# A change to a kernel

A Trainium2 kernel in Tile. Each change is traced through the code before it is run; then its result is given, and at the end why.

## The inputs

From the reference program:

~~~python
D_MODEL = 1024
BATCH = 1
SEQ = 256
DEPTH = 1
DEC_BATCH = 1
DEC_SEQ = 2048
PAST_LEN = 512
GRID_W = 64
N_HEADS = 4
HEAD_DIM = 64
V_DIM = 2 * HEAD_DIM
ATTN_WIDTH = N_HEADS * V_DIM
QK_WIDTH = N_HEADS * 2 * HEAD_DIM
N_FOUR_GROUPS = 4
FOUR_GROUP = 128
FOUR_WIDTH = N_FOUR_GROUPS * FOUR_GROUP
PROJ_WIDTH = 2 * QK_WIDTH + ATTN_WIDTH + FOUR_WIDTH
MIX_WIDTH = ATTN_WIDTH + FOUR_WIDTH
D_FF = 4 * D_MODEL
ROPE_BASE = 10000.0
ROPE_AXIS_DIM = HEAD_DIM // 2
Q_BLOCK = 128
EPS = 1e-6
kernel_name = "hybrid_diffattn_fnet_prefix_dit_step"
_drawn_inputs = setup_inputs
def setup_inputs(seed: int = 0) -> dict:
    key = jax.random.key(seed)
    ks = jax.random.split(key, 24)
    f32 = jnp.float32
    nrm = lambda k, shape, s: (jax.random.normal(k, shape, f32) * s)
    return {
        'x_prompt': nrm(ks[0], (BATCH, SEQ, D_MODEL), 1.0),
        'x_sample': nrm(ks[1], (DEC_BATCH, DEC_SEQ, D_MODEL), 1.0),
        'c': nrm(ks[2], (DEC_BATCH, D_MODEL), 1.0),
        'cache_k': nrm(ks[3], (DEC_BATCH, DEPTH, PAST_LEN, N_HEADS, 2, HEAD_DIM), 1.0),
        'cache_v': nrm(ks[4], (DEC_BATCH, DEPTH, PAST_LEN, N_HEADS, V_DIM), 1.0),
        'c_ctx': nrm(ks[5], (D_MODEL,), 1.0),
        'w_mod': nrm(ks[6], (DEPTH, D_MODEL, 6 * D_MODEL), 0.5 * D_MODEL ** -0.5),
        'b_mod': nrm(ks[7], (DEPTH, 6 * D_MODEL), 0.02),
        'norm1_g': 1.0 + nrm(ks[8], (DEPTH, D_MODEL), 0.02),
        'w_in': nrm(ks[9], (DEPTH, D_MODEL, PROJ_WIDTH), D_MODEL ** -0.5),
        'q_norm_g': 1.0 + nrm(ks[10], (DEPTH, HEAD_DIM), 0.02),
        'k_norm_g': 1.0 + nrm(ks[11], (DEPTH, HEAD_DIM), 0.02),
        'lambda_q1': nrm(ks[12], (DEPTH, HEAD_DIM), 0.1),
        'lambda_k1': nrm(ks[13], (DEPTH, HEAD_DIM), 0.1),
        'lambda_q2': nrm(ks[14], (DEPTH, HEAD_DIM), 0.1),
        'lambda_k2': nrm(ks[15], (DEPTH, HEAD_DIM), 0.1),
        'subln_g': 1.0 + nrm(ks[16], (DEPTH, V_DIM), 0.02),
        'w_four': nrm(ks[17], (DEPTH, N_FOUR_GROUPS, FOUR_GROUP, FOUR_GROUP), FOUR_GROUP ** -0.5),
        'w_out': nrm(ks[18], (DEPTH, MIX_WIDTH, D_MODEL), MIX_WIDTH ** -0.5),
        'norm2_g': 1.0 + nrm(ks[19], (DEPTH, D_MODEL), 0.02),
        'w1': nrm(ks[20], (DEPTH, D_MODEL, D_FF), D_MODEL ** -0.5),
        'w2': nrm(ks[21], (DEPTH, D_FF, D_MODEL), D_FF ** -0.5),
    }
def setup_inputs(seed=0):
    import zlib
    import numpy as np
    out = dict(_drawn_inputs(seed))
    spreads = {}
    factors = {'cache_k': 4.783,
     'cache_v': 4.024,
     'norm1_g': 3.117,
     'q_norm_g': 8.0,
     'k_norm_g': 2.759,
     'lambda_q1': 8.0,
     'lambda_k1': 3.667,
     'lambda_q2': 64.0,
     'lambda_k2': 8.0,
     'subln_g': 23.943,
     'norm2_g': 6.17}
    for name, (base, spread) in spreads.items():
        noise = np.random.default_rng([zlib.crc32(name.encode()), seed]).standard_normal(out[name].shape)
        drawn = base * np.exp(spread * noise) if base else spread * noise
        out[name] = __import__('jax').numpy.asarray(drawn.astype(out[name].dtype))
    for name, factor in factors.items():
        out[name] = (out[name] * factor).astype(out[name].dtype)
    return out
~~~

## The kernel

This version passes the check below. Parts that the changes do not touch are left out, as marked.

~~~python
import functools
import math
from contextlib import ExitStack
import numpy as np
import concourse.bass as bass
import concourse.tile as tile
from concourse import mybir
from concourse.masks import make_identity
F32 = mybir.dt.float32
F32R = mybir.dt.float32r
AF = mybir.ActivationFunctionType
ALU = mybir.AluOpType
# ... lines 13 to 15 left out
P = 128
D = 1024
KD = D // P
NP = 256
# ... lines 20 to 30 left out
def f32(ap):
    return ap.bitcast(F32)
def body(tc, a, out):
    nc = tc.nc
    ctx = ExitStack()
    with ctx:
        const = ctx.enter_context(tc.tile_pool(name="const", bufs=1))
        dram = ctx.enter_context(tc.tile_pool(name="dram", bufs=1, space=DRAM))
        def cst(name, shape, dt=F32):
# ... lines 40 to 51 left out
        xnew = [scratch(f"xnew{i}", [P, D]) for i in range(NT // P)]
# ... lines 53 to 55 left out
        tsum = [scratch(f"tsum{k}", [P, 3, 512]) for k in range(16)]
        sop = [[scratch(f"sd{p}_{b}", [P, 16, 384]) for b in range(3)] for p in range(8)]
# ... lines 58 to 74 left out
        def mm3(ps, lh, ll, rh, rl, first, last):
            nc.tensor.matmul(ps, lh, rh, start=first, stop=False)
            nc.tensor.matmul(ps, lh, rl, start=False, stop=False)
            nc.tensor.matmul(ps, ll, rh, start=False, stop=last)
# ... lines 79 to 152 left out
        FIN = {}
# ... lines 154 to 177 left out
        def gate_load(dst, n, s):
            nc.sync.dma_start(dst, gates[n][s:s + 1, :].partition_broadcast(P).rearrange("p o d -> p (o d)"))
# ... lines 180 to 191 left out
        def norm_scale(xt, dst=None):
            nc.vector.tensor_scalar_mul(xt if dst is None else dst, xt, NRS.pop())
        def norm(pool, xt, nm, dst=None):
            norm_sq(pool, xt, nm)
            norm_scale(xt, dst)
        def mod_T(pool, pps, xn, scale, shift0, s, nm, bufs=1):
# ... lines 198 to 209 left out
        with ExitStack() as c1:
            p1 = c1.enter_context(tc.tile_pool(name="p1", bufs=2))
# ... lines 212 to 220 left out
            X, HH, PJ, RS, QK = {}, {}, {}, {}, {}
# ... lines 222 to 229 left out
                hl = p1.tile([P, KD, P], F32R, tag="hl", name=f"hl{i}")
# ... lines 231 to 383 left out
            with tc.manual_schedule():
                with tc.tile_pool(name="p0r", bufs=3) as rows, tc.tile_pool(name="p0m", bufs=KD - 3, side="right") as more:
# ... lines 386 to 388 left out
                        wm.append((rows if k < 3 else more).tile([P, 2048], F32, tag="row", name=f"wm{k}"))
# ... lines 390 to 398 left out
                    acc = [f32(p1.tile([P, KD, P], F32R, tag=f"h{x}", name=f"macc_{x}")).rearrange("p k t -> p (k t)")[:, 0:768] for x in "hl"]
# ... lines 400 to 418 left out
                with tc.tile_pool(name="p0h", bufs=6, reuse_waits="tile") as halves:
# ... lines 420 to 456 left out
                    HH.update({i: tuple(p1.tile([P, KD, P], F32R, tag=f"h{x}", name=f"h{x}{i}") for x in "hl") for i in range(2)})
# ... lines 458 to 501 left out
                po = c1.enter_context(tc.tile_pool(name="p1o", bufs=2, reuse_waits="tile"))
# ... lines 503 to 551 left out
            with tc.manual_schedule():
# ... lines 553 to 562 left out
                fa = right.enter_context(tc.tile_pool(name="f_a", bufs=2, side="right", reuse_waits="tile"))
                def ft32(pool, tag, nm, bufs):
                    return pool.tile([P, 512], F32, tag=tag, name=nm, bufs=bufs)
                def split(src, nm):
                    hi, lo = (ft32(fa, "src", f"{nm}{x}", 12).bitcast(F32R) for x in "hl")
                    nc.scalar.copy(hi, src)
                    V.tensor_sub(lo, src, f32(hi))
                    return hi, lo
# ... lines 571 to 574 left out
                fa.tile([P, 512], F32, tag="src", name="src_first", bufs=12)
# ... lines 576 to 589 left out
                def s_load(t):
                    if t % 2 == 0:
                        m = fa.tile([P, 2, 512], F32, tag="ss", name=f"ss{t}", bufs=4)
                        SS.extend([m[:, 0, :], m[:, 1, :]])
                    nc.sync.dma_start(SS[t], fsum[t * P:t * P + P])
# ... lines 595 to 633 left out
        with ExitStack() as c2:
# ... lines 635 to 638 left out
            pp = c2.enter_context(tc.tile_pool(name="f_p", bufs=2, space=PSUM, reuse_waits="tile"))
# ... lines 640 to 669 left out
            def pab(nm):
                return pp.tile([P, 512], F32, tag="ab", name=f"pab{nm}", bufs=5)
# ... lines 672 to 723 left out
            REV = {}
            def reverse(n, t):
                d, T = DD[n], n // P // 2
# ... lines 727 to 730 left out
            def even_odd(n, t):
                if (n, t) not in REV:
                    reverse(n, t)
                d, T, ps = DD[n], n // P // 2, REV.pop((n, t))
# ... lines 735 to 762 left out
            with tc.manual_schedule():
# ... lines 764 to 783 left out
                A = [None] * 4
# ... lines 785 to 797 left out
                pend = None
                for g in range(4):
# ... lines 800 to 802 left out
                    B = evac(pa, 1, 512, f"o{g}_1")
# ... lines 804 to 807 left out
                    pend = g, A[g], B
# ... lines 809 to 812 left out
                for n, (ea, ma, eb, mb), w, p in (
# ... lines 814 to 817 left out
                    for g in range(4):
# ... lines 819 to 825 left out
                        last_put, pend = p, (g, nA, nB)
# ... lines 827 to 837 left out
        with ExitStack() as c3_:
            aks = [kv_even.enter_context(tc.tile_pool(name="a_ke", bufs=1, side="right", reuse_waits="tile")),
                   c3_.enter_context(tc.tile_pool(name="a_ko", bufs=1, side="right", reuse_waits="tile"))]
            at = c3_.enter_context(tc.tile_pool(name="a_t", bufs=2, reuse_waits="tile"))
# ... lines 842 to 846 left out
            PCUT = 1024
            @functools.cache
            def PRO():
                return pPO.tile([P, 512], F32, tag="po", name="po")
# ... lines 851 to 878 left out
            class Group:
# ... lines 880 to 895 left out
                def bank(self, nm, tag):
                    if self.edge is not None:
                        self.edge += 1
                        n = self.edge % (7 if self.last or self.drain else 8)
                        if n == 7:
                            return PRO()
                        tag = "pt" if n > 4 else "S"
                    if self.g == 1 and self.edge == 32:
                        self.edge = None
                    return (pS if tag == "S" else pT).tile([P, 512], F32, tag=tag, name=nm)
                def fill(self, j, m, b):
# ... lines 907 to 912 left out
                    S = self.bank(f"S{self.nm}_{j}_{m}_{b}", "S")
# ... lines 914 to 921 left out
                def exp(self, j, m, b):
                    nk, nm = self.hd.nk, f"{self.nm}_{j}"
                    c0 = b * 512
                    S = self.S.pop((j, m, b))
                    w = S.shape[1]
                    if m == 0:
                        if b == 0:
                            self.p0[j] = ap.tile([P, nk], F32, tag="P0", name=f"P0{nm}")
                        dst = self.p0[j][:, c0:c0 + w]
                    else:
# ... lines 932 to 934 left out
                        dst = self.p1[j, x][:, c0 - x * PCUT:c0 - x * PCUT + w]
                    nc.scalar.activation(dst, S, AF.Exp, bias=self.mx[j][:, m, 6:7], accum_out=self.sm[j][:, m, b:b + 1])
                def combine(self, j):
# ... lines 938 to 942 left out
                    for x in range(2):
                        lo, hi = (512 if j and self.last else 0, PCUT)[x], min(nk, (PCUT, 2560)[x])
# ... lines 945 to 964 left out
                def ah(self, kb):
                    full = kb in self.hd.vf
                    t = at.tile([P, 512], F32 if full else F32R, tag="af" if full else "ah", name=f"ah{self.nm}_{kb}", bufs=2 if full else 4)
                    (nc.vector.tensor_copy if self.drain and kb == FULL[0] else nc.scalar.copy)(t, self.pt[kb])
# ... lines 969 to 973 left out
                def mul(self, kb):
                    if self.po is None:
                        self.po = PRO()
                    A = self.A.pop(kb)
                    for t in range(2):
                        c = slice(t * 256, t * 256 + 256)
                        first = self.nmul == 0
                        self.nmul += 1
                        last = self.nmul == self.hd.nkt
# ... lines 983 to 1012 left out
            class Prompt(Group):
                def qload(self):
                    super().qload()
                    self.tl = [at.tile([P, 10], F32, tag="tlp", name=f"tl{self.nm}_{j}") for j in range(2)]
# ... lines 1017 to 1055 left out
            T = TSTEP
            u = T / 5.0
            def load_wout():
# ... lines 1059 to 1061 left out
                ts.append(ak.tile([P, NK[0] // P, 2, P], F32R, tag="V_0", name="wout2").rearrange("p t x e -> p (t x e)"))
# ... lines 1063 to 1076 left out
            for h in range(H):
# ... lines 1078 to 1082 left out
                add(base + 2 * T + 0.71, hp.load_v)
                gp = Prompt(hp, 0)
                G = [base + (AVS + 4 * g) * T for g in range(8)]
                add(G[1] - 3 * T, gp.qload)
                for j in range(2):
                    for m in range(2):
                        for t, fn in ((0.4, gp.scores), (0.85, gp.rowmax), (2.7, gp.exp)):
                            add(G[1 + 2 * j + m] + t * u, fn, j, m)
                    add(G[2 + 2 * j] + 8 * u, gp.combine, j)
                for t, fn, *args in ((0.25, gp.tr, 0), (0.9, gp.ah), (1.4, gp.al), (15.4, gp.mul, 0), (17.0, gp.mul, 1),
                                     (20.85, gp.o3), (39.5, gp.o4), (40.2, gp.o5), (40.6, gp.o6)):
                    add(G[5] + (t - 5 if h == H - 1 and t > 30 else t) * u, fn, *args)
                for g in range(hd.ng):
                    gr = Group(hd, g)
                    add(base - (4 if h or g > 1 else 3) * T + 0.6 * u if base else -3.03 * T, gr.qload)
                    for st in range(4):
                        j, m = divmod(st, 2)
                        t0 = base + st * T
                        for b in range(hd.nbk):
                            add(t0 - T + (0.76 + 0.66 * b) * u, gr.fill, j, m, b)
                            add(t0 - T + (1.26 + 0.66 * b) * u, gr.rowmax, j, m, b)
                            add(t0 + 0.66 * b * u, gr.exp, j, m, b)
                        add(t0 - 0.45 * u, gr.comb, j, m)
                        if m:
                            add(t0 + (4.5 if gr.last and j else 5.9) * u, gr.combine, j)
                            if gr.last and j:
                                add(t0 + T + 5.3 * u, gr.combine_v, j)
                    kbs = list(range(0, hd.nkt, 2))
                    for q in range(4):
                        w = base + (AVS + q) * T
                        if q % 2 == 0:
                            order = [kbs.pop(0) for _ in range(2)]
                            tr_t, ah_t, al_t = [0.7, 2.2], [3.3, 3.8], [4.6, 5.2]
                        else:
                            order = [kbs.pop(0) for _ in range(3)]
                            tr_t, ah_t, al_t = [0.7, 2.2, 3.86], [3.3, 3.8, 4.4], [None, 4.6, 5.2]
                        for n, kb in enumerate(order):
# ... lines 1120 to 1123 left out
                            add(w + T + (3.9 + 0.01 * n) * u, gr.mul, kb)
                            if q == 3 and not n:
                                add(w + 3.95 * u, gr.mul_part, kb)
                    w = base + (AVS + 5) * T + 1.0 * u
                    for t, fn in ((0, gr.o1), (0.4, gr.o2), (0.75 if gr.last else 4.25, gr.o3), (8.5, gr.o4), (9.2, gr.o5), (9.6, gr.o6)):
                        if gr.last and t:
                            LASTO.append(fn)
                        else:
                            add(w + t * u, fn)
                    base += 4 * T
            add(base - 16 * T, load_wout)
            add(base + T + 0.7 * u, mix0_load)
            add(base + (AVS - 1) * T + 2.5 * u, mix0_tr, gr)
            add(base + (AVS - 1) * T + 4.45 * u, mix0_copy)
            with tc.manual_schedule():
                for _, _, fn, args in sorted(ev, key=lambda e: (e[0], e[1])):
                    fn(*args)
        ORDER = (1, 6, 2, 7, 5, 4, 3)
        NF = DFF // P // 2
        w1s = a["w1"][0].rearrange("(k p) f -> p k f", p=P)
        RAW, HR = {}, {}
        def bf(q):
            b, f = divmod(q, NF)
            return b, (NF - 1 - f if b % 2 else f)
        def raw(nm, src):
            t = ms1.tile([P, 512], F32, tag="raw", name=nm, bufs=8)
            nc.sync.dma_start(t.rearrange("p (k f) -> p k f", f=src.shape[-1]) if len(src.shape) == 3 else t, src)
            return t
        def w_load(q):
            RAW[q] = {}
            for n in range(2):
                c0 = n * (DFF // 2) + bf(q)[1] * P
                for m in range(2):
                    nm = f"a{n + 1}{m + 1}"
                    RAW[q][nm] = raw(f"{nm}_{q}", w1s[:, 4 * m:4 * m + 4, c0:c0 + P])
        def hr_load(nm, src):
            t = ms1.tile([P, 4, 384], F32, tag="hr", name=nm, bufs=3)
            nc.sync.dma_start(t, src)
# ... lines 1162 to 1201 stand in the diff
        ITEMS = []
        for q in range(NQ):
            ITEMS += [(q, 1), (q, 6)] + ([(q - 1, 3)] if q else []) + [(q, 2), (q, 7), (q, 5), (q, 4)]
        ITEMS.append((NQ - 1, 3))
        def wset(q):
            return q - 1 if q and q % NF == 0 else q
        WO5, HO, LO, hp = {}, {}, [], {}
        LEFT = {1: "a11", 2: "a12", 3: "s4", 4: "a22", 5: "s1", 6: "s2", 7: "s3"}
        def w_cast(n):
            if n < len(ITEMS):
                q, p = wset(ITEMS[n][0]), ITEMS[n][1]
                if (q, p) not in WO5:
                    WO5[q, p] = op(f"W{q}_{p}")
                    nc.scalar.copy(WO5[q, p][0], RAW[q][LEFT[p]])
                    LO.append((q, p))
        def w_low():
            for q, p in LO:
                hi, lo = WO5[q, p]
                nc.vector.tensor_sub(lo, RAW[q][LEFT[p]], f32(hi))
            LO.clear()
        def h_halves(b, p, x):
            HR[b, p] = []
            for n in range(2):
                t = ms2s.tile([P, 2, 384], F32R, tag=f"s{x}", name=f"hs{b}_{p}_{n}", bufs=2)
                nc.sync.dma_start(f32(t), hop[p][b][:, 2 * n:2 * n + 2, :])
                HR[b, p].append((slice(2 * n, 2 * n + 2), f32(t)))
# ... lines 1228 to 1230 left out
        def h_parts(b, p):
            src = HR.pop((b, p))
            pool = hpa if p in (1, 6) else hp[p]
            hi = pool.tile([P, 4, 384], F32R, tag=f"mhh{p}", name=f"mhh{b}_{p}")
            lo = pool.tile([P, 4, 384], F32R, tag=f"mhl{p}", name=f"mhl{b}_{p}")
            HO[b, p] = hi, lo
            if pool is hpa and not b and p == 6:
                shift(hpa, 192, "b")
            src = src if isinstance(src, list) else [(slice(0, 4), src)]
            def high():
                for c, t in src:
                    nc.scalar.copy(hi[:, c, :], t)
            def rest():
                for c, t in src:
                    nc.vector.tensor_sub(lo[:, c, :], t, f32(hi[:, c, :]))
            return high, rest
        def w_ahead():
            R = RAW[0]
            for n in (1, 2):
                R[f"s{n}"] = f32(ms2s.tile([P, 2, 384], F32R, tag="sl", name=f"wsa{n}", bufs=2)).rearrange("p a b -> p (a b)")[:, 0:512]
# ... lines 1251 to 1254 left out
        def mlp_ahead(part):
            if part == 0:
                h_prep(0, ORDER[0])
            elif part == 3:
# ... lines 1259 to 1265 left out
            elif part == 1:
# ... lines 1267 to 1273 left out
        NTH = NT // P // 2
        seq = [i + s * NTH for i in range(NTH) for s in range(2)]
        LAST = seq[-1]
        fss = cst("fss", [P, 4])
        with c3o, ExitStack() as c4, ExitStack() as c4x, ExitStack() as c4w:
            tm = c4.enter_context(tc.tile_pool(name="o_m", bufs=2, reuse_waits="tile"))
            wl1 = c4.enter_context(tc.tile_pool(name="o_wl", bufs=1, reuse_waits="tile"))
            t4 = c4.enter_context(tc.tile_pool(name="o_t", bufs=2, reuse_waits="tile"))
            shift(t4, 128, "o")
            wh1 = c4.enter_context(tc.tile_pool(name="o_wh", bufs=1, reuse_waits="tile"))
            tg = c4.enter_context(tc.tile_pool(name="o_g", bufs=2, reuse_waits="tile"))
            tx = c4x.enter_context(tc.tile_pool(name="o_x", bufs=2, reuse_waits="tile"))
            wp0 = c4w.enter_context(tc.tile_pool(name="o_w0", bufs=1, reuse_waits="tile"))
            pp = c4.enter_context(tc.tile_pool(name="o_p", bufs=2, space=PSUM, reuse_waits="tile"))
            g1 = [tg.tile([P, D], F32, tag=f"g1_{s}", name=f"g1_{s}", bufs=1) for s in range(2)]
            WO = [[[q.tile([P, 512], F32R, tag=f"wo{x}{hf}_{k}", name=f"wo{x}{hf}_{k}") for k in range(KD)] for x, q in zip("hl", qs)]
                  for hf, qs in ((0, (wp0, wp0)), (1, (wh1, wl1)))]
            M, XT, XN, HT, PS = {}, {}, {}, {}, {}
# ... lines 1292 to 1297 left out
            def x_load(i):
                src = a["x_prompt"][0][i * P:i * P + P] if i < 2 else a["x_sample"][0][i * P - NP:i * P - NP + P]
                if i == LAST:
                    XT[i] = [f32(ms2s.tile([P, 2, 384], F32R, tag="sh", name=f"xo{i}_{hf}", bufs=2)).rearrange("p a b -> p (a b)")[:, 0:512]
                             for hf in range(2)]
                    for hf in range(2):
                        nc.sync.dma_start(XT[i][hf], src[:, hf * 512:hf * 512 + 512])
                else:
                    XT[i] = tx.tile([P, D], F32, tag="x", name=f"xo{i}", bufs=3)
                    nc.sync.dma_start(XT[i], src)
# ... lines 1308 to 1329 left out
            def out_mm(i, hf, k0=0, k1=KD):
                mh, ml = M[i]
                if not k0:
                    PS[i, hf] = pp.tile([P, 512], F32, tag="po", name=f"po4_{i}_{hf}", bufs=3)
                po = PS[i, hf]
# ... lines 1335 to 1351 left out
            def finish(i):
# ... lines 1353 to 1363 left out
                T = [t4.tile([P, 4, P], F32, tag="ht", name=f"ht{n}_{t}", bufs=6) for n in range(4)]
# ... lines 1365 to 1370 left out
            with tc.manual_schedule():
# ... lines 1372 to 1392 left out
                ms1 = ctx.enter_context(tc.tile_pool(name="m_s1", bufs=2, side="right"))
                ms2s = ctx.enter_context(tc.tile_pool(name="m_s2s", bufs=2, side="right", reuse_waits="tile"))
# ... lines 1395 to 1411 left out
                for n, i in enumerate(seq[2:], 2):
# ... lines 1413 to 1418 left out
                    if n == N4 - 1:
                        c4w.close()
                        c4x.close()
                        ms2 = ctx.enter_context(tc.tile_pool(name="m_s2", bufs=2, side="right", reuse_waits="tile"))
# ... lines 1423 to 1444 left out
        with c5r, ExitStack() as c5:
# ... lines 1446 to 1448 left out
            pp = c5.enter_context(tc.tile_pool(name="m_p", bufs=2, space=PSUM, reuse_waits="tile"))
            PSB, U, G = {}, {}, {}
# ... lines 1451 to 1459 left out
                TS[k] = ms1.tile([P, 4, 384], F32, tag="hr", name=f"ts{k}", bufs=3).rearrange("p a b -> p (a b)").rearrange("p (n c) -> p n c", n=3)
# ... lines 1461 to 1467 left out
            def mms(q, p):
                b = q // NF
                bank = {1: "A", 2: "A", 6: "B", 7: "B", 5: "C", 3: "C", 4: "D"}[p]
                first = p in (1, 6, 5, 4)
                if first:
                    PSB[q, bank] = pp.tile([P, 384], F32, tag=f"p{bank}", name=f"p{bank}{q}")
# ... lines 1474 to 1524 left out
            FIN = {}
            def flat(nm):
                return ms1.tile([P, 4, 384], F32, tag="hr", name=nm, bufs=3).rearrange("p a b -> p (a b)")
# ... lines 1528 to 1538 left out
            def fin_T(n):
# ... lines 1540 to 1542 left out
                bank, k0, k1 = (("C", 0, 3), ("D", 3, 6), ("D", 6, 8))[n]
# ... lines 1544 to 1554 left out
            def fin_sums(n):
                b11, b21, b12, b22 = FIN["a"][:, 0], FIN["a"][:, 1], FIN["h"][:, 0:4, :], FIN["h"][:, 4:8, :]
                if n == 0:
                    T = FIN["T"] = flat("tf").rearrange("p (n k t) -> p n k t", n=3, t=P)
                    nc.vector.tensor_sub(T[:, 0], b12, b11)
                    nc.vector.tensor_sub(T[:, 1], b22, T[:, 0])
                else:
                    T = FIN["T"]
                    nc.vector.tensor_sub(b12, b22, b12)
                    nc.vector.tensor_sub(T[:, 2], T[:, 1], b21)
                    FIN["t"] = ((5, T[:, 0]), (6, T[:, 1]), (7, b12), (4, T[:, 2]), (3, b22))
# ... lines 1566 to 1568 left out
            FINISH = {10: (fin_norm, ()), 12: (fin_scale, ()), 13: (fin_T, (0,)), 14: (fin_T, (1,)), 15: (fin_T, (2,)),
# ... lines 1570 to 1572 left out
            with tc.manual_schedule():
                for n, (q, p) in enumerate(ITEMS):
                    b, last = q // NF, q % NF == NF - 1 and q // NF < 2
# ... lines 1576 to 1596 left out
                    fn, args = FINISH.get(n, (None, ()))
                    if fn:
                        fn(*args)
# ... lines 1600 to 1609 left out
                    if nw < NQ and wset(nw) == nw:
                        for x in ({7: (1,), 5: (2,)} if q == 0 else {6: (0, 1), 2: (2,)}).get(p, ()):
# ... lines 1612 to 1616 left out
                    if last:
                        LAG.append((n + 2, b + 1, p))
                    if LAG and LAG[0][0] == n:
                        h_prep(*LAG.pop(0)[1:])
# ... lines 1621 to 1630 left out
                    if q - 1 in TSETS and p == 1:
                        ts_sum(TSETS.index(q - 1))
                    if q - 1 in TSETS and p == 7:
                        k = TSETS.index(q - 1)
                        nc.sync.dma_start(tsum[k], TS.pop(k))
                    if q and p in (2, 7, 5, 4):
                        if p == 2:
                            squares()
                        g_add(q - 1, (2, 7, 5, 4).index(p))
                    if q and p == 6:
                        g_stores(q - 1, 0)
# ... lines 1642 to 1658 stand in the diff
                    g_add(NQ - 1, n)
                g_stores(NQ - 1, 1)
        with ExitStack() as c6:
            wk = own["wk"] = c6.enter_context(tc.tile_pool(name="y_w", bufs=2, reuse_waits="tile"))
# ... lines 1663 to 1766 stand in the diff
    inv = (10000.0 ** (-np.arange(0, 32, 2, dtype=np.float32) / np.float32(32))).astype(np.float32)
    t = np.arange(NS)
    ar = ((t // GRID_W).astype(np.float32)[:, None] * inv).astype(np.float64)
    ac = ((t % GRID_W).astype(np.float32)[:, None] * inv).astype(np.float64)
    cos = np.concatenate([np.cos(ar), np.cos(ar), np.cos(ac), np.cos(ac)], 1)
    sin = np.concatenate([-np.sin(ar), np.sin(ar), -np.sin(ac), np.sin(ac)], 1)
    k["rope"] = np.concatenate([cos, sin], 1)
    def cs(n, p, q):
        ang = 2 * np.pi * ((p[:, None] * q[None, :]) % n) / n
        return np.cos(ang), np.sin(ang)
    def odd(n, rows, scale):
# ... lines 1778 to 1794 left out
_OUTS = [(1, NP, D), (1, NS, D), (NP, 512), (NP, 512)]
def _build(nc, inputs):
# ... lines 1797 to 1801 left out
    for n, v in arrays.items():
        a[n[3:]] = nc.dram_tensor(n, v.shape, mybir.dt.from_np(v.dtype), kind="ExternalInput").ap()
    outs = [nc.dram_tensor(f"out_{i}", s, F32, kind="ExternalOutput").ap() for i, s in enumerate(_OUTS)]
    return arrays, a, outs
def kernel(**inputs):
# ... lines 1807 to 1813 left out
    return (r["out_0"], r["out_1"],
            r["out_2"].reshape(1, 1, NP, 4, 2, 64), r["out_3"].reshape(1, 1, NP, 4, 128))
~~~

## The check

Each version is built for the chip and then run in the instruction-level simulator with its race detector on. The run must end, and the outputs must be finite and agree with the reference within bounds. A version can fail by a data race, a semaphore race, a deadlock, NaN or inf, wrong values, a read of memory that it has not written, or a refusal by the build. The simulator fills memory that was never written with NaN and refuses most reads of bytes that still belong to an earlier tile. Tile gives a tile its slot at its first write; tiles of one tag take their slots in the order in which the code first writes them, while other ready work may be reordered; a deadlock over slots is found when the kernel is built. The race detector takes semaphore waits and drains, with what follows from them, as order. Queue order serves between TensorE's matmuls and transposes, except in the row-tile case below; on another engine it does not order a compute instruction's write after an earlier compute instruction's read, whatever the distance. It also counts as data races, when nothing orders them, two engines on one PSUM bank and 32-partition quadrant, reads included; two matmuls from different row tiles of one tiling mode into one bank and quadrant; and two Pool instructions in which different Q7 cores both read or both write the same 16 partitions, the cores being counted from each operand's start partition. A wait on an engine's compute instruction covers its earlier compute instructions. Most reads of SBUF or PSUM bytes last written under another tensor's name are refused, padding included.

## Change 1, to the kernel above

~~~diff
--- before.py
+++ after.py
@@ -1162,40 +1162,102 @@
             return t
         def h_load(b, p):
             HR[b, p] = hr_load(f"hr{b}_{p}", hop[p][b])
-        OPB, AHEAD = 9, 6
+        OPB = 9
         PO = (1, 2, 6, 7, 5, 3, 4)
         w2s = a["w2"][0].rearrange("(n k p) o -> p n k o", p=P, k=16)
-        TR, TO, SR, SO, own = {}, {}, {}, {}, {}
-        def op(nm, shared=True):
-            if shared:
-                return [ms2.tile([P, 512], F32R, tag=f"op{x}", name=f"op{x}{nm}", bufs=OPB) for x in "hl"]
-            return [own["wk"].tile([P, 512], F32R, tag=f"t{x}", name=f"t{x}{nm}", bufs=16 + AHEAD - OPB) for x in "hl"]
-        def t_load(n):
-            p, k = PO[n // 16], n % 16
-            TR[n] = []
-            for rc in {1: (11,), 2: (21,), 3: (22,), 5: (0,), 7: (1,), 6: (2,), 4: (2, 21)}[p]:
+        own = {}
+        def op(nm):
+            return [ms2.tile([P, 512], F32R, tag=f"op{x}", name=f"op{x}{nm}", bufs=OPB) for x in "hl"]
+        UPS, LSP = 56, 3
+        TA, TB, B1, B2, B4, X12, PT, PS_ = {}, {}, {}, {}, {}, {}, {}, {}
+        def t_src(i, k):
+            src = []
+            for rc in {1: (11,), 2: (21,), 3: (22,), 5: (0,), 7: (1,), 6: (2,), 4: (2, 21)}[PO[i]]:
                 r, c = divmod(rc, 10)
-                src = w2s[:, r - 1, k, (c - 1) * 512:c * 512] if r else tsum[k][:, c]
-                TR[n].append(raw(f"b{rc}_{n}", src))
-        def t_prep(n):
-            src, *more = TR.pop(n)
-            for t in more:
-                nc.vector.tensor_sub(src, src, t)
-            hi, lo = op(f"T{n}", n % (16 + AHEAD) < OPB)
-            nc.scalar.copy(hi, src)
-            nc.vector.tensor_sub(lo, src, f32(hi))
-            TO[n] = hi, lo
-        def s_load(m):
-            i, r = divmod(m, 12)
-            b, c = divmod(r, 4)
-            SR[m] = hr_load(f"sr{m}", sop[PO[i]][b][:, 4 * c:4 * c + 4, :])
-        def s_prep(m):
-            src = SR[m // 2][:, m % 2 * 2:m % 2 * 2 + 2, :]
-            pool, bufs = (ms2s, 2) if m % 3 < 2 else (own["t6"], 1)
-            hi, lo = (pool.tile([P, 2, 384], F32R, tag=f"s{x}", name=f"s{x}{m}", bufs=bufs) for x in "hl")
-            nc.scalar.copy(hi, src)
-            nc.vector.tensor_sub(lo, src, f32(hi))
-            SO[m] = hi, lo
+                src.append(w2s[:, r - 1, k, (c - 1) * 512:c * 512] if r else tsum[k][:, c])
+            return src
+        def t_load(i, k):
+            src, *more = t_src(i, k)
+            if k < 8:
+                t = TA[i, k] = raw(f"ya{i}_{k}", src)
+            else:
+                t = TB[i, k - 8] = own["wk"].tile([P, 512], F32, tag="yb", name=f"yb{i}_{k}", bufs=8)
+                nc.sync.dma_start(t, src)
+            for m in more:
+                d = own["wk"].tile([P, 512], F32, tag="yt", name=f"yt{i}_{k}", bufs=2)
+                nc.sync.dma_start(d, m)
+                nc.vector.tensor_sub(t, t, d)
+        def s_cols(dst, i, k, n, row):
+            S = sop[PO[i]]
+            for lo, hi, b, c in ((0, 384, 0, 0), (384, 512, 1, 0)) if row == 0 else ((0, 256, 1, 128), (256, 512, 2, 0)):
+                nc.sync.dma_start(dst[:, :, lo:hi], S[b][:, k:k + n, c:c + hi - lo])
+        def x11_load(i, m):
+            if m < 3:
+                t = ms1.tile([P, 4, 384], F32, tag="hr", name=f"x11_{i}_{m}", bufs=3).rearrange("p a b -> p (a b)")
+            else:
+                t = own["t6"].tile([P, 1280], F32, tag="x3", name=f"x11_{i}_{m}", bufs=1)
+            v, o = (t[:, c:c + 2 * w].rearrange("p (k t) -> p k t", k=2) for c, w in ((0, 512), (1024, 128)))
+            s_cols(v, i, 2 * m, 2, 0)
+            nc.sync.dma_start(o, sop[PO[i]][2][:, 2 * m:2 * m + 2, 256:384])
+            B1[i, m] = v, o
+        def x2_load(i, m, h):
+            t = own["t6"].tile([P, 2, 512], F32, tag=f"x2{h}", name=f"x2{h}_{i}_{m}", bufs=4)
+            s_cols(t, i, 8 * h + 2 * m, 2, 1)
+            (B4 if h else B2)[i, m] = t
+        def x12_load(i, k, first):
+            n = X12.setdefault("n", 0)
+            X12["n"] = n + 1
+            if n % 5 < 4:
+                t = f32(ms2s.tile([P, 2, 384], F32R, tag="s" + "hl"[n % 5 % 2], name=f"x12_{n}", bufs=2)).rearrange("p a b -> p (a b)")
+            else:
+                t = own["t6"].tile([P, 640], F32, tag="x12", name=f"x12_{n}", bufs=1)
+            s_cols(t[:, 0:512].unsqueeze(1), i, 8 + k, 1, 0)
+            if first:
+                nc.sync.dma_start(t[:, 512:640], sop[PO[i]][2][:, 8 + k, 256:384])
+            X12[i, k] = t
+        def row(B, i, k):
+            return B[i, k // 2][:, k % 2, :]
+        def split(nm, src):
+            hi, lo = op(nm)
+            for n, x in enumerate(src):
+                c = slice(n * x.shape[1], (n + 1) * x.shape[1])
+                nc.scalar.copy(hi[:, c], x)
+                nc.vector.tensor_sub(lo[:, c], x, f32(hi[:, c]))
+            return hi, lo
+        def y_part(i, s, k):
+            t, c = {1: (TA, 1), 3: (TA, 1), 4: (TA, 0), 5: (TB, 0), 6: (TB, 1)}[s]
+            return t[i, k][:, c * 256:c * 256 + 256]
+        def prep(u):
+            i, r = divmod(u, UPS)
+            s, k = divmod(r, 8)
+            nm = f"{i}_{s}_{k}"
+            if s in (0, 2):
+                t = split("t" + nm, [(TB if s else TA)[i, k]])
+            elif k % 2 == 0:
+                hi, lo = split("t" + nm, [y_part(i, s, k + n) for n in range(2)])
+                t = hi[:, 0:256], lo[:, 0:256]
+                PT[u + 1] = hi[:, 256:512], lo[:, 256:512]
+            else:
+                t = PT.pop(u)
+            if s == 0:
+                x, o = (v[:, k % 2, :] for v in B1[i, k // 2])
+            elif s == 2:
+                b = X12.pop((i, k))
+                x, o = b[:, 0:512], b[:, 512:640]
+            else:
+                x, o = (row({1: B2, 3: B2, 5: B4, 6: B2}[s], i, k) if s != 4 else B1[i, k // 2][0][:, k % 2, :]), None
+            sx = split("s" + nm, [x])
+            if o is not None:
+                if u < LSP:
+                    if not u:
+                        PS_["od"] = [ms2s.tile([P, 2, 384], F32R, tag=f"s{z}", name=f"od{z}", bufs=2).rearrange("p a b -> p (a b)") for z in "hl"]
+                    ox = [z[:, u * P:u * P + P] for z in PS_["od"]]
+                else:
+                    ox = [own["t6"].tile([P, P], F32R, tag=f"od{z}", name=f"od{z}{nm}", bufs=4) for z in "hl"]
+                nc.scalar.copy(ox[0], o)
+                nc.vector.tensor_sub(ox[1], o, f32(ox[0]))
+                sx += tuple(ox) if isinstance(sx, tuple) else ox
+            PT["u", u] = t, sx
         LEAD = 4
         NQ = 3 * NF
         TSETS = [b * NF + q for b, q0, w in ((0, 4, 5), (1, 1, 6), (2, 1, 5)) for q in range(q0, q0 + 2 * w, 2)]
@@ -1642,17 +1704,16 @@
                     if q > 1 and p == 1:
                         g_stores(q - 2, 1)
                     if q == NQ - 1 and p == 7:
-                        s_load(0)
-                        for n in range(4):
-                            t_load(n)
-                        s_load(1)
+                        x11_load(0, 0)
+                        for n in range(3):
+                            t_load(0, n)
+                        x11_load(0, 1)
+                        t_load(0, 3)
                     if q == NQ - 1 and p == 4:
-                        t_prep(0)
-                        s_prep(0)
-                        for n in (1, 2):
-                            t_prep(n)
+                        prep(0)
+                        prep(1)
                 squares()
-                s_prep(1)
+                prep(2)
                 g_stores(NQ - 2, 1)
                 g_stores(NQ - 1, 0)
                 for n in range(4):
@@ -1663,104 +1724,204 @@
             t6 = own["t6"] = c6.enter_context(tc.tile_pool(name="y_t", bufs=2, reuse_waits="tile"))
             pp = c6.enter_context(tc.tile_pool(name="y_p", bufs=2, space=PSUM, reuse_waits="tile"))
             g2 = [wk.tile([P, D], F32, tag=f"g2_{s}", name=f"g2_{s}", bufs=1) for s in range(2)]
-            UU, U3, X, ST = {}, {}, {}, []
-            def target(p, t):
-                return {2: (t, 0), 5: (t + NTH, 1), 3: (t, 1), 4: (t + NTH, 0)}.get(p)
-            def x_load(i, b):
-                for j in range(3):
-                    tg = target(PO[i], 3 * b + j)
-                    if tg:
-                        X[j] = t6.tile([P, 512], F32, tag="x", name=f"x{i}_{b}_{j}", bufs=4)
-                        nc.sync.dma_start(X[j], xnew[tg[0]][:, tg[1] * 512:tg[1] * 512 + 512])
-            def y_post(i, b, j, ps):
-                p, t = PO[i], 3 * b + j
+            NB = ("11", "12", "21", "22")
+            UU, U3 = ({x: t6.tile([P, 4, 256], F32, tag=f"{n}{x}", name=f"{n}{x}", bufs=1) for x in NB} for n in ("uu", "u3"))
+            for n, D_ in (("uu", UU), ("u3", U3)):
+                D_["o"] = t6.tile([P, 512], F32, tag=f"{n}o", name=f"{n}o", bufs=1)
+            L2, X, DST = {}, {}, {}
+            def at2(nm, i):
+                return t6.tile([P, 4, 256], F32, tag=nm, name=f"{nm}{i}", bufs=1)
+            def flat2(t):
+                return t.rearrange("p t c -> p (t c)")
+            def places(i, x):
+                p = PO[i]
+                up, hf = {2: (0, 0), 5: (NTH, 1), 3: (0, 1), 4: (NTH, 0)}[p]
+                t0, n, c0, w = (8, 1, 0, 512) if x == "o" else (4 * (int(x[0]) - 1), 4, 256 * (int(x[1]) - 1), 256)
+                t0, c = up + t0, slice(hf * 512 + c0, hf * 512 + c0 + w)
+                if t0 == 0:
+                    return [(0, 2, 1, out[0][0][0:2 * P, c], c), (2, 2, 0, out[1][0][0:2 * P, c], c)], t0, c
+                r = t0 * P - NP
+                return [(0, n, 0, out[1][0][r:r + n * P, c], c)], t0, c
+            def x_load(i, x):
+                _, t0, c = places(i, x)
+                X[x] = t = t6.tile([P, 4, 256], F32, tag="x", name=f"x{i}_{x}", bufs=1)
+                if x == "o":
+                    X[x] = t = flat2(t)[:, 0:512]
+                    nc.sync.dma_start(t, xnew[t0][:, c])
+                else:
+                    for n in range(4):
+                        nc.sync.dma_start(t[:, n, :], xnew[t0 + n][:, c])
+            def temp(i, x):
+                p = PO[i]
+                if p == 5:
+                    t = t6.tile([P, 4, 256], F32, tag="c", name=f"c{i}_{x}", bufs=1)
+                    return flat2(t)[:, 0:512] if x == "o" else t
+                return (UU if p in (1, 6, 3) else U3)[x]
+            def pre(i, x):
+                p, f = PO[i], L2[i, "3"] if x[0] == "2" else L2[i, "2"]
+                d = DST[i, x] = temp(i, x)
                 if p == 1:
-                    UU[t] = t6.tile([P, 512], F32, tag=f"uu{t}", name=f"uu{t}", bufs=1)
-                    nc.scalar.copy(UU[t], ps[j])
                     return
-                if p == 6:
-                    nc.vector.tensor_add(UU[t], ps[j], UU[t])
+                if p == 4:
+                    nc.gpsimd.tensor_sub(d, d, f)
                     return
-                if p == 7:
-                    U3[t] = t6.tile([P, 512], F32, tag=f"u3{t}", name=f"u3{t}", bufs=1)
-                    nc.vector.tensor_add(U3[t], ps[j], UU[t])
+                nc.gpsimd.tensor_add(d, U3[x] if p == 5 else UU[x], f)
+                if p == 5:
+                    nc.gpsimd.tensor_add(UU[x], UU[x], f)
+            def fin(i, x, ps):
+                p = PO[i]
+                v = ps if x == "o" else ps.rearrange("p (t c) -> p t c", t=4)
+                minus = (x == "21") != (p == 4)
+                if x in ("11", "o"):
+                    d = DST[i, x] = temp(i, x)
+                    if p == 1:
+                        nc.scalar.copy(d, v)
+                        return
+                    src = {2: UU, 6: UU, 7: UU, 5: U3, 3: UU, 4: U3}[p][x]
+                else:
+                    d = DST[i, x]
+                    src = d if p != 1 else L2[i, "3"] if x[0] == "2" else L2[i, "2"]
+                (nc.vector.tensor_sub if minus else nc.vector.tensor_add)(*((d, src, v) if minus else (d, v, src)))
+                if p == 5:
+                    (nc.vector.tensor_sub if minus else nc.vector.tensor_add)(*((UU[x], UU[x], v) if minus else (UU[x], v, UU[x])))
+            def gain(i, x):
+                d = DST[i, x]
+                for t0, n, s, _, c in places(i, x)[0]:
+                    if x == "o":
+                        nc.vector.tensor_mul(d, d, g2[s][:, c])
+                    else:
+                        v = d[:, t0:t0 + n, :]
+                        nc.vector.tensor_mul(v, v, g2[s][:, c].unsqueeze(1).to_broadcast([P, n, 256]))
+            def resid(i, x):
+                nc.vector.tensor_add(DST[i, x], DST[i, x], X[x])
+            def y_store(i, x):
+                d = DST.pop((i, x))
+                for t0, n, _, dst, _ in places(i, x)[0]:
+                    if x == "o":
+                        nc.sync.dma_start(dst, d)
+                    else:
+                        nc.sync.dma_start(dst.rearrange("(t p) c -> p t c", p=P), d[:, t0:t0 + n, :])
+            def s_copy(i):
+                L2[i, "s"] = at2("s", i)
+                nc.scalar.copy(flat2(L2[i, "s"]), BANK[i, "A"])
+            def t7_copy(i):
+                L2[i, "7"] = at2("t7", i)
+                nc.scalar.copy(flat2(L2[i, "7"]), BANK[i, "B"])
+            def u3_make(i):
+                t, d = L2[i, "s"], L2[i, "7"]
+                nc.vector.tensor_add(flat2(t), BANK[i, "B"], flat2(t))
+                nc.gpsimd.tensor_sub(d, t, d)
+                L2[i, "3"], L2[i, "2"] = t, d
+            def y_sum(n, i, k):
+                a, b = TA[i, k], TB[i, k]
+                d1, d3, d2, d4 = a[:, 0:256], a[:, 256:512], b[:, 0:256], b[:, 256:512]
+                if n == 3:
+                    nc.gpsimd.tensor_sub(d3, d4, d3)
+                elif n == 2:
+                    nc.gpsimd.tensor_add(d3, d3, d1)
+                elif n == 1:
+                    nc.gpsimd.tensor_sub(d1, d4, d3)
+                else:
+                    nc.gpsimd.tensor_sub(d2, d3, d2)
+            def x_sum(n, i, m):
+                if n == 4:
+                    d = row(B2, i, m)
+                    nc.gpsimd.tensor_sub(d, X12.pop((i, m))[:, 0:512], d)
                     return
-                c = t6.tile([P, 512], F32, tag="c", name=f"c{i}_{t}", bufs=4)
-                if p == 4:
-                    nc.vector.tensor_sub(c, U3[t], ps[j])
+                b1, b2 = B1[i, m][0], B2[i, m]
+                if n == 3:
+                    nc.gpsimd.tensor_sub(b2, b1, b2)
+                elif n == 2:
+                    nc.gpsimd.tensor_sub(b2, B4[i, m], b2)
                 else:
-                    nc.vector.tensor_add(c, ps[j], U3[t] if p == 5 else UU[t])
-                if p == 5:
-                    nc.vector.tensor_add(UU[t], ps[j], UU[t])
-                tt, hf = target(p, t)
-                s = 1 if tt < 2 else 0
-                nc.vector.tensor_mul(c, c, g2[s][:, hf * 512:hf * 512 + 512])
-                nc.vector.tensor_add(c, c, X[j])
-                dst = out[0][0][tt * P:tt * P + P] if s else out[1][0][tt * P - NP:tt * P - NP + P]
-                ST.append((dst[:, hf * 512:hf * 512 + 512], c))
-            def y_store():
-                for dst, c in ST:
-                    nc.sync.dma_start(dst, c)
-                ST.clear()
-            PREP, BLOCKS = {}, {4: 2}
+                    nc.gpsimd.tensor_add(b1, b2, b1)
+            TASK, BANK = {}, {}
+            def do(u, prio, fn, *args):
+                TASK.setdefault(max(u, 0), []).append((prio, u, len(TASK), fn, args))
+            BK = "ABABCDC"
             for i in range(7):
-                for k in range(16):
-                    n = i * 16 + k
-                    if i == 0:
-                        if k >= 3:
-                            PREP.setdefault((0, 0, k - 3), []).append(n)
-                    elif k < AHEAD:
-                        PREP.setdefault((i - 1, 1, 2 * k + 1), []).append(n)
-                    else:
-                        PREP.setdefault((i - 1, 2, 1 + 3 * (k - AHEAD) // 2), []).append(n)
+                u0 = i * UPS
+                p = PO[i]
+                for k in range(8):
+                    if i or k > 3:
+                        do(u0 + k - 8, 0, t_load, i, k)
+                    do(u0 + k - 5, 0, t_load, i, k + 8)
+                    do(u0 + 16 + k - 8, 0, x12_load, i, k, True)
+                    do(u0 + 36 + k, 0, x12_load, i, k, False)
+                    for n, u in ((3, 1), (2, 10), (1, 18), (4, 27)):
+                        do(u0 + u + k, 1, y_sum, n, i, k)
+                    do(u0 + 41 + k, 1, x_sum, 4, i, k)
+                for m in range(4):
+                    if i or m > 1:
+                        do(u0 + 2 * m - 8, 0, x11_load, i, m)
+                    do(u0 + 2 * m - 4, 0, x2_load, i, m, 0)
+                    do(u0 + 2 * m + 4, 0, x2_load, i, m, 1)
+                    for n, u in ((3, 1), (2, 10), (1, 18)):
+                        do(u0 + u + 2 * m, 1, x_sum, n, i, m)
+                do(u0 + 9, 3, s_copy, i)
+                do(u0 + 17, 3, t7_copy, i)
+                do(u0 + 34, 3, u3_make, i)
+                for x, b, e in (("11", "A", 26), ("o", "o", 36), ("22", "C", 42), ("21", "D", 50), ("12", "C", 58)):
+                    if x in NB[1:]:
+                        do(u0 + e - 5, 1.5, pre, i, x)
+                    if i == 6 and x == "12":
+                        continue
+                    do(u0 + e, 3, lambda i, x, b: fin(i, x, BANK[i, b]), i, x, b)
+                    if p in (2, 5, 3, 4):
+                        do(u0 + e - (4 if x == "o" else 3), 0, x_load, i, x)
+                        do(u0 + e + 1, 3, gain, i, x)
+                        do(u0 + e + 2, 3, resid, i, x)
+                        do(u0 + e + 5, 0, y_store, i, x)
+            do(60, 0, gate_load, g2[0], 1, 0)
+            do(62, 0, gate_load, g2[1], 1, 1)
+            u0 = 6 * UPS
+            do(u0 + 53, 0, x_load, 6, "12")
+            do(u0 + 54, 3, gain, 6, "12")
+            do(u0 + 55, 3, resid, 6, "12")
+            def bank(i, s):
+                if s in (0, 1, 4, 5):
+                    BANK[i, BK[s]] = pp.tile([P, 1024], F32, tag="ps", name=f"ps{i}_{s}", bufs=3)
+                if s == 0:
+                    BANK[i, "o"] = pp.tile([P, 512], F32, tag="po", name=f"po{i}", bufs=2)
+                return BANK[i, BK[s]], BANK[i, "o"]
+            def mm3s(ps, l, r, first, last):
+                for n, (x, y) in enumerate(((0, 0), (0, 1), (1, 0))):
+                    nc.tensor.matmul(ps, l[x], r[y], start=first and not n, stop=last and n == 2, skip_group_check=True)
             with tc.manual_schedule():
-                pend, NM, loaded, KS = None, 7 * 24, 4, []
-                for i in range(7):
-                    for b in range(3):
-                        ps = [pp.tile([P, 512], F32, tag="ps", name=f"ps{i}_{b}_{j}", bufs=6) for j in range(3)]
-                        for k in range(16):
-                            n, m = i * 16 + k, (i * 3 + b) * 8 + k // 2
-                            for x in PREP.get((i, b, k), ()):
-                                while loaded < 112 and loaded <= x + BLOCKS.get(PO[loaded // 16], 3):
-                                    t_load(loaded)
-                                    loaded += 1
-                                t_prep(x)
-                            if k % 2 == 0:
-                                if m + 2 < NM:
-                                    s_prep(m + 2)
-                                if m % 2 == 0 and m // 2 + 2 < NM // 2:
-                                    s_load(m // 2 + 2)
-                            if pend and k in (1, 3, 5):
-                                y_post(pend[0], pend[1], k // 2, pend[2])
-                            if k == 9:
-                                y_store()
-                            if k == 12 and (i, b) != (6, 2):
-                                x_load(i, b)
-                            if (i, b, k) == (6, 2, 6):
-                                x_load(i, b)
-                            if (i, b) == (6, 2) and 9 <= k < 12:
-                                j = k - 9
-                                u = U3[6 + j]
-                                nc.vector.tensor_mul(u, u, g2[0][:, 0:512])
-                                nc.vector.tensor_add(u, u, X[j])
-                            if i == 0 and b == 1 and k in (2, 10):
-                                gate_load(g2[k // 8], 1, k // 8)
-                            KS.append((k, SO[m], TO[n]))
-                            if i == 6 and b == 2 and 12 <= k < 15:
-                                continue
-                            for j in range(3):
-                                c = slice(j * P, j * P + P)
-                                for x, (sh, sl), (th, tl) in KS:
-                                    mm3(ps[j], sh[:, x % 2, c], sl[:, x % 2, c], th, tl, x == 0, x == 15)
-                            KS.clear()
-                        pend = i, b, ps
-                for j in range(3):
-                    t = 6 + j
-                    c = t6.tile([P, 512], F32, tag="c", name=f"cl{t}", bufs=4)
-                    nc.vector.tensor_mul(c, ps[j], g2[0][:, 0:512])
-                    nc.vector.tensor_sub(c, U3[t], c)
-                    r = (t + NTH) * P - NP
-                    nc.sync.dma_start(out[1][0][r:r + P, 0:512], c)
+                hold = []
+                for u in range(7 * UPS):
+                    i, r = divmod(u, UPS)
+                    s, k = divmod(r, 8)
+                    tasks = sorted(TASK.pop(u, ()), key=lambda e: e[:3])
+                    for e in tasks:
+                        if e[0] < 2:
+                            e[3](*e[4])
+                    if LSP <= u + LSP < 7 * UPS:
+                        prep(u + LSP)
+                    for e in tasks:
+                        if e[0] > 2:
+                            e[3](*e[4])
+                    if k == 0:
+                        ps, po = bank(i, s)
+                    hold.append((k, PT.pop(("u", u))))
+                    if u >= 7 * UPS - 3 and u < 7 * UPS - 1:
+                        continue
+                    for j in range(4):
+                        c = slice(j * P, j * P + P)
+                        for kk, (t, sx) in hold:
+                            mm3s(ps[:, j * 256:j * 256 + 256], (sx[0][:, c], sx[1][:, c]), (t[0][:, 0:256], t[1][:, 0:256]),
+                                 s in (0, 1, 4, 5) and kk == 0 and j % 2 == 0, kk == 7 and s not in (0, 1, 4))
+                    for kk, (t, sx) in hold:
+                        if s in (0, 2):
+                            mm3s(po, sx[2:4], t, s == 0 and kk == 0, s == 2 and kk == 7)
+                    hold.clear()
+                d, z = DST[6, "12"], L2[6, "s"]
+                c = places(6, "12")[2]
+                for j in range(4):
+                    nc.vector.tensor_mul(z[:, j, :], ps[:, j * 256:j * 256 + 256], g2[0][:, c])
+                    nc.vector.tensor_sub(d[:, j, :], d[:, j, :], z[:, j, :])
+                    r = (NTH + j) * P - NP
+                    nc.sync.dma_start(out[1][0][r:r + P, c], d[:, j, :])
     return dict(att=att, four=four, xnew=xnew)
 def _consts():
     k = {}
~~~

### Trace

1. Hunks in order.
 - Hunk 1 replaces the operand preparation. `op` keeps tag `op{x}`, bufs 9. Y tiles use `raw` (8), `yb` (8) and `yt` (2). X tiles use `hr` (3), `x3` (1), `x20`/`x21` (4 each). `x12_load` rotates over `sh`, `sl` (2 each) and `x12` (1). `od` tiles appear, and `prep(u)` is new.
 - Hunk 2, the MLP tail: first loads, then `prep(0)`, `prep(1)`, `prep(2)`.
 - Hunk 3, the last stage: a second Winograd level, UPS = 56 units per product. `ps` is [P,1024] bufs 3, `po` bufs 2. `uu*`, `u3*`, `s`, `t7`, `x`, `c` all have bufs 1. A `TASK` table holds tasks by unit, and GpSimd does the sums.

2. Algebra. `y_sum` 3, 2, 1, 4 gives T3 = Y22-Y12, T2 = T3+Y11, T1 = Y22-T2, T4 = T2-Y21. `x_sum` gives S3 = X11-X21, S2 = X22-S3, S1 = S2+X11, S4 = X12-S2. The banks "ABABCDC" hold P1, P7, P1+P2, P7+P6, P5, P4, P5+P3. `u3_make` forms U3 = P7+P6+P1 and U2 = U3-P7. Blocks 12 and 22 add U2 or U3, and 21 subtracts P4. For PO = 4, `minus = (x == "21") != (p == 4)` flips the signs as needed. The values close.

3. Columns. Row half 0 takes tokens 0..383 and 384..511; half 1 takes 512..767 (block 1 from 128) and 768..1023. The odd tile is block 2, 256:384. `x3` needs 1024 + 256 = 1280 columns. All fit.

4. PSUM. `ps` takes 3 x 2 banks and `po` 2, so 8. `start` falls at j = 0 and j = 2, k = 0. It clears one 2 KiB bank, so j = 1 and j = 3 find clear bits and overwrite, as the Trainium skill's PSUM page describes. Slots: A at 0 (read until 26), B at 8 (until 34), C at 32 (until 58), D at 40 in A's slot, next A at 56 in B's, next B at 64 in D's. Each is read out first. `s_copy` at 9 reads A before s = 2 writes at 16. GpSimd operands are all SBUF tiles; none is `ps`. Closed.

5. `op`, 9 slots. `prep(u+3)` runs before the matmuls of u. Four full units hold 8 tiles; paired units hold at most 7. Tile n+9 is always written after tile n's matmul. Closed.

6. Y and X tiles. `raw` for i+1 is loaded at 48+k, last read at 29+k. `yb` is loaded at 51+k, last read at 45+k. `x20` is reloaded at 52+2m, last read at 46+2m; `x21` at 60+2m against 38+2m. `hr` is reloaded at 48+2m against 30+2m. All close.

7. Space. `y_t`: 36 (uu, u3) + 8 (s, t7) + 4 (x) + 4 (c) + 32 + 5 + 2.5 + 4 = 95.5 KiB. `y_w`: 8 + 16 + 4 = 28. The printed tags of the other open pools add 34 + 12 + 36, so 205.5 KiB before the constants. The old stage gives 200 by the same sum. The constants and any further tags are left out, so the total against about 208 KiB cannot be finished. This stays a risk, not a finding.

8. `x12` rotation. Tile n+5 takes tile n's slot: `sh` serves n%5 = 0, 2, `sl` serves 1, 3, and `x12` serves 4. The `True` loads run at u0+8+k, and `prep` of s = 2 reads at loop u0+16+k-3 = u0+13+k. At i = 0, u = 13, the tasks below priority 2 run first, so `x12_load(0, 5, True)` is written before `prep(16)` reads n = 0. The `sh` order is od, n0, n2, n5, so n5 needs n0's slot. Does this hang? If slots are given strictly in program order, yes, here. If each engine only keeps its own order, no: the reads of n0 are on Scalar and Vector, and nothing they need stands behind that DMA. The second reading has to be carried further.

9. The `False` loads run at u0+36+k, and their reader is `x_sum(4)` at u0+41+k on GpSimd. At u0+41 the load with k = 5 has priority 0 and `x_sum(4, i, 0)` priority 1. The load on Sync therefore waits for GpSimd to execute `x_sum(4, i, 0)`, which is written later in the code. Alone this is still no cycle between engines.

10. Tag `c`, bufs 1, used for PO = 5 (i = 4). `temp` makes a new `c` per block. Block "o": `fin` at 36 writes it, `gain` 37, `resid` 38, `y_store` at 36+5 = 41. Block "22": `pre` at 42-5 = 37 makes its own `c`, and `nc.gpsimd.tensor_add(d, U3[x] if p == 5 else UU[x], f)` is its first write. The only slot is held by "o" until the store at 41 has read it. GpSimd stands at unit 37 until that Sync DMA completes.

11. Can Sync reach the store? At u0+41, Sync has both `x12_load(4, 5, False)` and `y_store(4, "o")`, priority 0, the same u. The sort key is (prio, u, len(TASK)). The load was entered in the `k` loop, before the `x` loop entered the store, so its len is no larger; on a tie the stable sort keeps it first. The load is n = 4*16+8+5 = 77 and needs the slot of n = 72, the k = 0 `False` tile. That tile's only reader is `x_sum(4, 4, 0)`, on GpSimd at 41, behind the blocked `pre(4, "22")` of 37.

12. The cycle: `pre(4, "22")` waits for `y_store(4, "o")`; the store is behind `x12_load(4, 5, False)` on Sync; that load waits for `x_sum(4, 4, 0)`; that sum is behind `pre(4, "22")` on GpSimd. Both queues keep the written order under `tc.manual_schedule()`. Could n = 77 use another slot? 77 % 5 = 2 gives `sh`, whose two slots hold n = 72 and n = 75. n = 75 is read only at 44, also on GpSimd. No escape.

13. The later `c` reuses ("21" written at 45, store of "22" at 47; "12" at 53, store of "21" at 55) have the same written-before-release shape. Tag `x` is clean: loads at 23, 32, 39, 47, 55 against `resid` at 28, 38, 44, 52. The last block (units 389 and 390 held, 391 issuing all three) is sound.

14. Weighing. Values, PSUM and most slots hold. Slot reuse does not: with strict program order the build stops at the first product, unit 13 (step 8); with only per-engine order the cycle of step 12 closes in the fifth product. Both are deadlocks over slots. The rival is a space refusal, which the printed lines cannot settle. The forecast is a deadlock found when the kernel is built.

Verdict before the run: it deadlocks (chance of passing: 9 in 100).

### Result

The version deadlocked.

~~~text
DeadlockException: Deadlock detected!
Tile c4_22_31996 (needed by I-31997, InstTensorTensor from kernel.py::1768) is waiting for a slot of tag 'c' of pool 'y_t' (bufs=1); all of that tag's slots are held by c4_o_31978.
Tile x12_77_32092 (needed by I-32093, InstDMACopy from kernel.py::1193) is waiting for a slot of tag 'sh' of pool 'm_s2s' (bufs=2); all of that tag's slots are held by x12_72_31971, x12_75_32042.
If the tiles on a line above must be live at the same time, raise bufs= for their tag or give some of them another tag.
  line 1972, in kernel: with tile.TileContext(nc, schedule_with_timeline_sim=True) as tc:
~~~

## Trying a fix

Steps 10 to 12: `c4_22` is `pre(4, "22")` at 37, `c4_o` its holder until 41; `x12_77`, ahead of that store, needs `x12_72`, read by GpSimd behind `pre`. The repair issues each PO = 5 `pre` after the preceding store, covering step 13's blocks, without more space.

~~~diff
--- before.py
+++ after.py
@@ -1864,5 +1864,5 @@
                 for x, b, e in (("11", "A", 26), ("o", "o", 36), ("22", "C", 42), ("21", "D", 50), ("12", "C", 58)):
                     if x in NB[1:]:
-                        do(u0 + e - 5, 1.5, pre, i, x)
+                        do(u0 + e - (1 if p == 5 else 5), 1.5, pre, i, x)
                     if i == 6 and x == "12":
                         continue
~~~

For PO = 5, `pre` moves to 41, 49 and 57, after the stores at 41, 47 and 55 and before `fin` at 42, 50 and 58. At 41 priority puts `x_sum(4, 4, 0)` ahead of `pre`, so `x12_77` gets its slot and Sync reaches the store. No space is added, and `s` and `t7` live until 65. The remaining risk is a later race or wrong values that the deadlock hid; a pass is likelier than not. Chance of passing: 77 in 100.

The patched version passed the check.

The run confirms that issuing `pre` after the earlier store breaks the cycle; the patched version was not run on a chip. It cures the fault and gives up, for PO = 5, four units of `pre`'s lead over `fin`. The same inversion stands in `x12_load`, at 8 + k and 36 + k, from k = 5, and could be mended. "`s` and `t7` live until 65" errs for `t7`, next written at 73.

## Why change 1 failed

The deciding rule, from the message and the code: a slot is released only by the last use of its tile, and each engine keeps its written order here. A first write placed ahead of that release on another engine is therefore safe only if neither the release nor anything in front of it on its queue waits, directly or through other work, on the writer or on what stands behind the writer.

Before the change, tag `c` had four slots for three tiles per block, and `y_store` at k = 9 came before the next block's writes.

On a chip. The build stops while the instructions are being ordered, so no program exists and nothing reaches a chip.

The trace in hindsight. Steps 10 to 12 decided it, and 12 names the tiles of the message. The recounts hold for n = 77 and for `c`: 37 against 41, 45 against 47 and 53 against 55.

Step 8 left two readings of slot order open. The results settle them: the build got past unit 13 of the first product, and the patched version passes with that inversion still in place, so order is kept per engine and the strict branch repeated in step 14 does not apply.

The message does not report step 13's later `c` pairs; the patched version reorders them too, and no run tried them alone. Step 7 rested on left-out constants; the patched version has the same tile sizes and builds, so space was no fault.

To carry over. When tasks are placed by a time table over tags with few slots, check for each tag that the last use of the old tile is written before the first write of the new one. Where it is not, follow what that release needs and what stands ahead of it on its own queue, since two such inversions across two engines can close a cycle.
